# A change to a kernel

A Trainium2 kernel in raw Bass. Each change is traced through the code before it is run; then its result is given, and at the end why.

## The inputs

From the reference program:

~~~python
D_MODEL = 1024
BATCH = 1
SEQ = 512
DEPTH = 2
GRID_W = 64
CTX_LEN = 256
HEAD_DIM = 64
D_MIX = D_MODEL
A_HEADS = D_MIX // (2 * HEAD_DIM)
A_DIM = A_HEADS * HEAD_DIM
B_Q_HEADS = D_MIX // (2 * HEAD_DIM)
B_KV_HEADS = max(1, B_Q_HEADS // 4)
B_Q_DIM = B_Q_HEADS * HEAD_DIM
B_KV_DIM = B_KV_HEADS * HEAD_DIM
C_HEADS = D_MIX // HEAD_DIM
C_DIM = C_HEADS * HEAD_DIM
EVEN_SPLITS = (3 * A_DIM, A_DIM, A_HEADS, A_HEADS, A_HEADS, A_HEADS, B_Q_DIM, B_KV_DIM, B_KV_DIM)
IN_EVEN = sum(EVEN_SPLITS)
IN_ODD = 3 * C_DIM
SHORT_CONV = 3
DELTA_CHUNK = 64
Q_BLOCK = 128
NA_ROWS_MAX = 8
NA_COLS = 16
ROPE_THETA = 10000.0
N_EXPERTS = 16
EXPERT_FF = D_MODEL
EC_CAPACITY = 2
N_EVEN = (DEPTH + 1) // 2
N_ODD = DEPTH // 2
EPS = 1e-6
F32 = jnp.float32
kernel_name = 'hybrid_deltanet_gqa_natten_ecmoe_dit'
~~~

The reference program's inputs, by name, type and shape:

~~~text
x: float32 [1, 512, 1024]
c: float32 [1, 1024]
ctx: float32 [1, 256, 1024]
c_ctx: float32 [1024]
ada_w: float32 [2, 1024, 6144]
ada_b: float32 [2, 6144]
ln1_g: float32 [2, 1024]
ln2_g: float32 [2, 1024]
even_w_in: float32 [1, 1024, 2848]
even_conv_w: float32 [1, 3, 1536]
even_a_log: float32 [1, 2, 8]
even_dt_bias: float32 [1, 2, 8]
even_out_norm_g: float32 [1, 64]
even_q_norm_g: float32 [1, 64]
even_k_norm_g: float32 [1, 64]
even_w_out: float32 [1, 1024, 1024]
odd_w_in: float32 [1, 1024, 3072]
odd_rpb: float32 [1, 16, 15, 31]
odd_w_out: float32 [1, 1024, 1024]
router_w: float32 [2, 1024, 16]
expert_w_gate: float32 [2, 16, 1024, 1024]
expert_w_up: float32 [2, 16, 1024, 1024]
expert_w_down: float32 [2, 16, 1024, 1024]
final_norm_g: float32 [1024]
~~~

## The kernel

This version passes the check below. Parts that the changes do not touch are left out, as marked.

~~~python
from contextlib import ExitStack
import numpy as np
import concourse.bass as bass
from concourse import mybir
from concourse.alu_op_type import AluOpType as ALU
ACT = mybir.ActivationFunctionType
AX = mybir.AxisListType.X
F32 = mybir.dt.float32
P = 128
D = 1024
KT = D // P
CTX, LAT = 256, 512
TOK = CTX + LAT
CT, LT = CTX // P, LAT // P
NT = CT + LT
HD = 64
# ... lines 17 to 98 left out
        self.eng, self.sem, self.count = eng, sem, 0
# ... lines 100 to 109 left out
def bc(ap, shape):
    return ap.broadcast_to(shape)
def build(nc, t, out):
    ctx = ExitStack()
    with ctx:
        def sb(name, words):
            return ctx.enter_context(nc.sbuf_tensor(name + "_sb", [P, words], F32))
        def sem(name):
            return ctx.enter_context(nc.semaphore(name))
        ps = ctx.enter_context(nc.psum_tensor("ps", [P, 8, 512], F32))
        hs = sb("h", NT * D)
        H = hs[:, :].rearrange("p (t d) -> p t d", t=NT)
# ... lines 122 to 134 left out
        AT = scale_t[:, :].rearrange("p (w v k) -> p w v k", w=2, v=2)
        stat_t = sb("stats", 32)
        eps_t = sb("eps", 2)
        EPSC, ONE = eps_t[:, 0:1], eps_t[:, 1:2]
# ... lines 139 to 141 left out
        def region(first, words, pattern=None, **kw):
            assert first + words <= WORK, (first, words, WORK)
            ap = work[:, first:first + words]
            return ap.rearrange(pattern, **kw) if pattern else ap
# ... lines 146 to 153 left out
        def add(kind, *args):
# ... lines 155 to 171 left out
        dve_step, pool_step = sem("dve_step"), sem("pool_step")
# ... lines 173 to 214 left out
        def ada_rows_dve(dve, l, r, bank):
# ... lines 216 to 218 left out
            nc.vector.tensor_tensor(ROWS[:, r, :], ps[:, bank, :], ROWS[:, r, :], ALU.add).then_inc(rows_ok, 1)
# ... lines 220 to 248 left out
        def norm_act(act, n, tiles, junk, ctx_too, w, A, ready):
# ... lines 250 to 258 left out
            nc.scalar.activation(stat_t[:, 8 + tiles[0]:8 + NT], stat_t[:, tiles[0]:NT], ACT.Sqrt,
                                 bias=EPSC, scale=1.0 / D).then_inc(rt_ok, 1)
# ... lines 261 to 264 left out
            for k in range(KT):
                act.wait_ge(tr_ok, KT * runs + k + 1)
                nc.scalar.activation(A[:, k, 0:CTX], ps[:, 2 * (k % 2) + 1, 0:CTX], ACT.Identity,
                                     scale=AT[:, w, 1, k:k + 1], bias=modT[:, 1, 3 * w, k:k + 1]) \
                    .then_inc(ac_ok, 1)
        def norm_dve(dve, n, tiles, xn, w, A, by_column=False):
            runs, tiles0, ctx0 = before(n)
            dve.wait_ge(rt_ok, runs + 1)
            nc.vector.reciprocal(stat_t[:, 16 + tiles[0]:16 + NT], stat_t[:, 8 + tiles[0]:8 + NT]).then_inc(rc_ok, 1)
# ... lines 274 to 281 left out
            for k in range(KT):
# ... lines 283 to 287 left out
                nc.vector.tensor_scalar(dst, src, AT[:, w, 0, k:k + 1], modT[:, 0, 3 * w, k:k + 1],
                                        ALU.mult, ALU.add).then_inc(am_ok, 1)
        def norm_pe(pe, n, tiles, xn, ctx_too):
            runs, tiles0, ctx0 = before(n)
            pe.wait_ge(xn_ok, tiles0 + len(tiles))
            for k in range(KT):
# ... lines 294 to 297 left out
                for tt in tiles:
                    bank, col = (2 * (k % 2) + 1, tt * P) if tt < CT else (2 * (k % 2), (tt - CT) * P)
# ... lines 300 to 310 left out
        ZS = region(11776, NT * 512, "p (t n) -> p t n", t=NT)
# ... lines 312 to 331 left out
        GO = region(30440, 64)
        CW = region(30504, CONV_TILES * 3, "p (c w) -> p c w", w=3)
        YC = H
# ... lines 335 to 391 left out
        def proj_act(act):
            for j in range(NT, 3 * NT):
                tt = j % NT
                projected(act, j // NT, tt)
                if j < 2 * NT:
                    nc.scalar.copy(QKB[:, tt, 0:512], ps[:, j % 4, :]).then_inc(tp_act, 1)
                else:
                    nc.scalar.activation(ZS[:, tt, :], ps[:, j % 4, :], ACT.Silu).then_inc(tp_act, 1)
# ... lines 400 to 409 left out
        def gates_dve(dve, step):
            dve.wait_ge(tp_dve, NT)
            dve.wait_ge(qtp_load, 16 * 7)
            nc.vector.tensor_tensor(v4(LA), AB[:, :, :, 0, :],
                                    bc(DTB.rearrange("p (d h) -> p d h", d=2).unsqueeze(1), [P, NT, 2, 8]),
                                    ALU.add).then_inc(ab_x, 1)
            dve.wait_ge(ab_e, 5)
            step(nc.vector.scalar_tensor_tensor(LA, LA, 0.0, TMPE, ALU.max, ALU.add))
            nc.vector.scalar_tensor_tensor(LA.rearrange("p (t m) -> p t m", t=NT),
                                           LA.rearrange("p (t m) -> p t m", t=NT), -1.0,
                                           bc(ALOG.unsqueeze(1), [P, NT, 16]), ALU.mult, ALU.mult).then_inc(ab_la, 1)
            step(nc.vector.tensor_scalar(v4(TMPG), GB[:, :, :, 1, :], 1.0, None, ALU.add))
            nc.vector.reciprocal(GB[:, :, :, 1, :], v4(TMPG)).then_inc(ab_beta, 1)
# ... lines 423 to 428 left out
        def gates_act(act):
# ... lines 430 to 433 left out
            nc.scalar.activation(TMPE, TMPG, ACT.Exp, scale=-1.0).then_inc(ab_e, 1)
            nc.scalar.activation(ALOG, ALOG, ACT.Exp).then_inc(ab_e, 1)
            nc.scalar.activation(GB[:, :, :, 1, :], AB[:, :, :, 1, :], ACT.Exp, scale=-1.0).then_inc(ab_e, 1)
            act.wait_ge(ab_e, 4)
            nc.scalar.activation(TMPE, TMPE, ACT.Ln, bias=ONE).then_inc(ab_e, 1)
# ... lines 439 to 460 left out
        def bnorm_act(act):
            act.wait_ge(tp_dve, NT)
            act.wait_ge(tp_act, NT)
            for tt in range(NT):
                if tt >= 2:
                    act.wait_ge(bss_ok, tt - 1)
                nc.scalar.activation(SQJ[:, tt % 2, :], QKB[:, tt, :], ACT.Square).then_inc(bsq_ok, 1)
            act.wait_ge(bss_ok, NT)
            nc.scalar.activation(SS[:, 64:124], SS[:, 0:60], ACT.Sqrt, bias=EPSC, scale=1.0 / HD).then_inc(brt_ok, 1)
        def bnorm_dve(dve, step):
            for tt in range(NT):
                dve.wait_ge(bsq_ok, tt + 1)
                nc.vector.tensor_reduce(SS[:, tt * 10:tt * 10 + 10], SQJ[:, tt % 2, :].rearrange(
                    "p (h d) -> p h d", d=HD), AX, ALU.add).then_inc(bss_ok, 1)
# ... lines 475 to 477 left out
            for tt in range(NT):
# ... lines 479 to 495 left out
                nc.vector.tensor_tensor(x2, T[2], T[3], ALU.add).then_inc(bqk_ok, 1)
# ... lines 497 to 514 left out
        def btrans_act(act):
            act.wait_ge(qtp_zero, 1)
            for tt in range(NT):
# ... lines 518 to 520 left out
                nc.scalar.copy(KTB[:, tt * P:(tt + 1) * P], ps[:, 2 * (tt % 2) + 1, 0:P]).then_inc(bqt_act, 1)
# ... lines 522 to 524 left out
        def gqa_pe(pe):
# ... lines 526 to 546 left out
            for n in range(ITEMS):
# ... lines 548 to 554 left out
                for c in range(nk):
                    bank, col = (4 + c // 4, c % 4 * P) if nk > 2 else (4 + c, 0)
# ... lines 557 to 567 left out
        def gqa_dve(dve, step):
# ... lines 569 to 574 left out
            def tile_out(tt):
                dve.wait_ge(gq_exp, 8 * tt + 8)
                nc.vector.reciprocal(RINV[:, 8 * tt:8 * tt + 8], RSUM[:, 8 * tt:8 * tt + 8]).then_inc(gq_rinv, 1)
# ... lines 578 to 584 left out
            for n in range(ITEMS + 1):
                if n < ITEMS:
# ... lines 587 to 589 left out
                    nc.vector.tensor_reduce(NEGM[:, n % 2:n % 2 + 1],
                                            ps[:, 2 * (n % 2):2 * (n % 2) + 2, :].rearrange("p b n -> p (b n)")[:, 0:keys(n)],
                                            AX, ALU.max, negate=True).then_inc(gq_max, 1)
# ... lines 593 to 599 left out
        def gqa_act(act):
            for n in range(ITEMS + 1):
# ... lines 602 to 609 left out
                if n >= 1:
# ... lines 611 to 614 left out
                    if keys(m) > CTX:
                        nc.scalar.copy(PT[:, m % 2, 512:768], ps[:, 5, 0:256]).then_inc(gq_pta, 1)
                    else:
                        nc.scalar.copy(PT[:, m % 2, P:2 * P], ps[:, 5, 0:P]).then_inc(gq_pta, 1)
# ... lines 619 to 624 left out
        def conv_pe(pe):
            def back(c):
# ... lines 627 to 631 left out
                for tt in range(NT):
                    bank, col = (b, (tt - CT) * P) if tt >= CT else (b + 1, tt * P)
# ... lines 634 to 648 left out
        def conv_act(act):
# ... lines 650 to 653 left out
            for c in range(CONV_TILES + 3):
                if c < CONV_TILES:
# ... lines 656 to 658 left out
                    nc.scalar.copy(XS[:, c % 2, 1:1 + CTX], ps[:, 2 * (c % 2) + 1, 0:CTX])
                    nc.scalar.copy(XS[:, c % 2, 2 + CTX:2 + TOK], ps[:, 2 * (c % 2), :]).then_inc(cv_x, 1)
                if 1 <= c <= CONV_TILES:
# ... lines 662 to 665 left out
                    nc.scalar.activation(CC[:, m % 3, 0:CTX], CV[:, m % 2, 0:CTX], ACT.Silu)
                    nc.scalar.activation(CC[:, m % 3, CTX:TOK], CV[:, m % 2, CTX + 1:TOK + 1], ACT.Silu).then_inc(cv_s, 1)
                    if c == CONV_TILES - 1:
                        dnorm_roots_act(act)
                if c >= 3:
                    m = c - 3
                    act.wait_ge(cv_tr, m + 1)
                    nc.scalar.copy(QKVT[:, 0:CT, m * P:(m + 1) * P],
                                   ps[:, 5 + 2 * (m % 2), 0:CTX].rearrange("p (t n) -> p t n", n=P)).then_inc(cv_outa, 1)
                if c == CONV_TILES - 2:
                    dnorm_act(act)
        def conv_dve(dve):
# ... lines 678 to 680 left out
            for g in (0, 1 + CTX, XW - 1):
                last = nc.vector.memset(XS[:, :, g:g + 1], 0.0)
            last.then_inc(cv_zero, 1)
            for c in range(CONV_TILES + 2):
                if c < CONV_TILES:
# ... lines 686 to 690 left out
                    step(nc.vector.scalar_tensor_tensor(y, x[:, 1:n + 1], CW[:, c, 1:2], y, ALU.mult, ALU.add))
                    nc.vector.scalar_tensor_tensor(y, x[:, 2:n + 2], CW[:, c, 2:3], y, ALU.mult, ALU.add).then_inc(cv_c, 1)
                if c >= 2:
                    m = c - 2
                    dve.wait_ge(cv_tr, m + 1)
                    nc.vector.tensor_copy(QKVT[:, CT:NT, m * P:(m + 1) * P],
# ... lines 697 to 699 left out
                elif c == CONV_TILES - 1:
                    dnorm_roots_dve(dve, step)
                    dnorm_scale_dve(dve, 0)
                elif c >= CONV_TILES:
# ... lines 704 to 706 left out
        ORDER = [(0, 0), (1, 1), (1, 0), (0, 1), (2, 0), (5, 1), (3, 0), (4, 1), (4, 0), (3, 1), (5, 0), (2, 1)]
# ... lines 708 to 724 left out
        S = region(30504, 1024, "p (d q n) -> p d q n", d=2, q=4)
        DO = heads(31528, HD)
        ATB = region(5120, 2048, "p (b h n) -> p b h n", b=2, h=8)
        RR, VN = heads(7168, HD), heads(7680, HD)
# ... lines 729 to 734 left out
            return RMS[g % 2]
        def EB(n):
            return EBS[n % 4]
        def attn(i, h):
            if i < FIRST:
# ... lines 740 to 745 stand in the diff
        (dn_e, dn_rb, dn_t, dn_kt, dn_qt, dn_rm, dn_eye, dn_v, dn_wd, dn_lp, dn_la, dn_ld, dn_cp, dn_cd, dn_ktl, dn_ok, dn_ra) = (
            sem("dn_" + n) for n in "e rb t kt qt rm eye v wd lp la ld cp cd ktl ok ra".split())
        GT_, V32_, G64_, VAB_ = range(4)
        def lp(stage, g, t_, d=1):
            return 12 * g + ((t_ + 1, 2 + t_ + 1)[stage] if stage < G64_ else 4 * (stage - 1) + 2 * t_ + d + 1)
        def lv(stage, g, t_):
            return 8 * g + 2 * stage + t_ + 1
        def lv2(stage, t_):
            return 2 * stage + t_ + 1
# ... lines 755 to 776 left out
        def dnorm_act(act):
            act.wait_ge(cv_outd, AK // P)
            act.wait_ge(cv_outa, AK // P)
            for tt in range(NT):
                if tt >= 2:
                    act.wait_ge(head_ss, tt - 1)
                nc.scalar.activation(DJ(tt), QKVT[:, tt, 0:AK].rearrange("p (w n) -> p w n", w=2), ACT.Square).then_inc(head_sq, 1)
        def dnorm_roots_act(act):
            act.wait_ge(head_ss, NT)
            nc.scalar.activation(DSS[:, 1, :], DSS[:, 0, :], ACT.Sqrt, bias=EPSC).then_inc(head_rt, 1)
            nc.scalar.activation(DSILU, EPSC, ACT.Silu)
        def dnorm_sums_dve(dve):
            for tt in range(NT):
                dve.wait_ge(head_sq, tt + 1)
                nc.vector.tensor_reduce(DSS[:, 0, tt * 16:tt * 16 + 16].rearrange("p (w h) -> p w h", w=2),
                                        DJ(tt).rearrange("p w (h d) -> p w h d", d=HD), AX, ALU.add).then_inc(head_ss, 1)
        def dnorm_roots_dve(dve, step):
            dve.wait_ge(head_rt, 1)
            r = DSS[:, 2, :].rearrange("p (t w h) -> p t w h", t=NT, w=2)
            step(nc.vector.reciprocal(DSS[:, 2, :], DSS[:, 1, :]))
            step(nc.vector.tensor_scalar(r[:, :, 0, :], r[:, :, 0, :], HD ** -0.5, None, ALU.mult))
        def dnorm_scale_dve(dve, g):
            dve.wait_ge(cv_outa, AK // P)
            for tt in GROUPS[g]:
                x = QKVT[:, tt, 0:AK].rearrange("p (h d) -> p h d", d=HD)
                nc.vector.tensor_tensor(x, x, bc(DSS[:, 2, tt * 16:tt * 16 + 16].unsqueeze(2), [P, 16, HD]),
# ... lines 803 to 817 left out
        def prep_pe(pe, g):
# ... lines 819 to 822 left out
            elif g == 2:
                pe.wait_ge(dn_ok, FIRST)
            for t_, tt in enumerate(GROUPS[g]):
                if g == 1:
                    pe.wait_ge(dn_rm, muls(0, 2 * t_ + 1))
                for c in range(8):
                    bank = gram_bank(t_, 0) + (1 if c < 4 else 0)
# ... lines 830 to 841 left out
        def levels_pe(pe, g):
# ... lines 843 to 846 left out
            else:
                pe.wait_ge(dn_ok, RUNS[1][1])
# ... lines 849 to 858 left out
            for t_ in range(2):
                n = 2 * g + t_
                pe.wait_ge(dn_la, lv(GT_, g, t_))
                if g == 2:
                    pe.wait_ge(dn_ld, lv2(GT_, t_))
                for d in range(2):
                    s = 2 * t_ + d
                    for h in range(8):
                        o = d * 256 + h * 32
                        for b in range(2):
                            a, c = slice(64 * b, 64 * b + 32), slice(64 * b + 32, 64 * b + 64)
# ... lines 870 to 875 left out
            for t_ in range(2):
                n = 2 * g + t_
                pe.wait_ge(dn_la, lv(V32_, g, t_))
                if g == 2:
                    pe.wait_ge(dn_ld, lv2(V32_, t_))
# ... lines 881 to 889 left out
            for t_ in range(2):
                n = 2 * g + t_
                for d in range(2):
                    s = 2 * t_ + d
                    if g == 2 and d == 1:
                        pe.wait_ge(dn_ld, lv2(G64_, t_))
                    else:
                        pe.wait_ge(dn_la, lv(G64_, g, t_))
# ... lines 898 to 906 left out
        def chunk_first_pe(pe, i):
            tt, d = ORDER[i]
            if i >= 2:
                pe.wait_ge(dn_cd, cd("s", i - 2))
                pe.wait_ge(dn_ok, i - 1)
# ... lines 912 to 917 left out
        def chunks_pe(pe, lo, hi):
# ... lines 919 to 925 left out
            for i in range(lo, hi):
                tt, d = ORDER[i]
# ... lines 928 to 930 left out
                for h in range(8):
                    mm = pe.matmul(ps[:, 4, h * HD:(h + 1) * HD], WX[:, w_slot(tt, d), h, :], RR[:, h, :],
# ... lines 933 to 942 left out
                                   KTL[:, i % 2, 2 * q:2 * q + 2, :].rearrange("p h n -> p (h n)"),
                                   VN[:, 2 * q:2 * q + 2, :].rearrange("p h n -> p (h n)"), start=True, stop=True)
                mm.then_inc(dn_cp, 1)
                pe.wait_ge(dn_back[i % 2], 16 * (i // 2 + 1))
                for h in range(8):
# ... lines 948 to 953 stand in the diff
            levels_pe(pe, 0)
            chunks_pe(pe, *RUNS[0])
            prep_pe(pe, 2)
            levels_pe(pe, 1)
            chunks_pe(pe, *RUNS[1])
            levels_pe(pe, 2)
            chunks_pe(pe, *RUNS[2])
        def decay_act(act, n):
# ... lines 962 to 964 left out
            for h in range(8):
                last = nc.scalar.activation(e[:, h, :], e[:, h, :], ACT.Abs, bias=GB[:, tt, d, 0, h:h + 1], scale=-1.0)
            last.then_inc(dn_e, 1)
            act.wait_ge(dn_e, 2 * n + 1)
            nc.scalar.activation(e, e, ACT.Exp, scale=-1.0).then_inc(dn_e, 1)
        def beta_act(act, n):
            g, (tt, d) = n // 4, PREP[n]
            act.wait_ge(dn_e, 2 * n + 2)
            for h in range(8):
                last = nc.scalar.activation(RM(g)[:, n % 4, h, :], EB(n)[:, h, :], ACT.Copy, scale=GB[:, tt, d, 1, h:h + 1])
            last.then_inc(dn_ra, 1)
        def pack_act(act, g):
            for s in range(4):
                act.wait_ge(dn_rm, 8 * g + s + 1)
                for b in range(4):
                    r = slice(32 * b, 32 * b + 32)
                    last = nc.scalar.copy(packed(s)[r], RM(g)[r, s, :, 32 * b:32 * b + 32])
            last.then_inc(dn_ra, 1)
        def turned_act(act, n):
# ... lines 984 to 986 left out
            nc.scalar.copy(KTR[:, tt].rearrange("p q n -> p (q n)"), ps[:, gram_bank(t_, 0), :]).then_inc(dn_kt, 1)
            nc.scalar.copy(QKVT[:, tt, 0:512], ps[:, gram_bank(t_, 0) + 1, :]).then_inc(dn_qt, 1)
        def pair_psum(rows, bank, d):
            return ps[rows, bank, d * 256:d * 256 + 256].rearrange("p (h n) -> p h n", h=8)
        def diag(v, s):
            return v.rearrange("p (t d h) n -> p d t h n", t=2, d=2)[:, s]
        def levels_act(act, g):
# ... lines 994 to 998 left out
            for b in range(2):
                r = slice(32 * b, 32 * b + 32)
                nc.scalar.copy(t64[r, :, :, 32 * b:32 * b + 32], diag(VLO, 0)[r])
                r = slice(64 + 32 * b, 96 + 32 * b)
                nc.scalar.copy(t64[r, :, :, 32 * b:32 * b + 32], diag(VUP, 1)[r])
            if g < 2:
                act.wait_ge(dn_spill[3], 16 * (g + 2))
            for t_ in range(2):
                act.wait_ge(dn_lp, lp(GT_, g, t_))
                if g < 2:
                    nc.scalar.activation(GT[96:128, t_, :], ps[96:128, LBANK[t_][1], :], ACT.Copy, scale=-1.0)
                nc.scalar.activation(GT[32:64, t_, :], ps[32:64, LBANK[t_][0], :], ACT.Copy, scale=-1.0).then_inc(dn_la, 1)
            act.wait_ge(dn_zero, g // 2 + 1)
            for t_ in range(2):
                act.wait_ge(dn_lp, lp(V32_, g, t_))
                if g < 2:
                    nc.scalar.copy(w[64:96, 0, t_, :, 96:128], pair_psum(slice(64, 96), LBANK[t_][1], 0))
                    nc.scalar.copy(t64[64:96, t_, :, 32:64], pair_psum(slice(64, 96), LBANK[t_][1], 1))
                    nc.scalar.copy(w[96:128, 1, t_, :, 64:96], pair_psum(slice(96, 128), LBANK[t_][1], 1))
# ... lines 1018 to 1029 stand in the diff
                if g < 2:
                    act.wait_ge(dn_lp, lp(VAB_, g, t_, 1))
                    last = nc.scalar.copy(w[64:128, 1, t_, :, 0:64],
                                          ps[64:128, LBANK[t_][1], :].rearrange("p (h n) -> p h n", h=8))
                last.then_inc(dn_la, 1)
        def dn_act(act):
# ... lines 1036 to 1049 left out
            for n in range(8, 12):
                if n == 8:
                    act.wait_ge(dn_lp, lp(G64_, 0, 1, 1))
                decay_act(act, n)
                beta_act(act, n)
            turned_act(act, 4)
            turned_act(act, 5)
# ... lines 1057 to 1062 stand in the diff
                if s % 2 == 0:
                    dve.wait_ge(dn_t, 4 * g + s // 2 + 3)
                if g == 0:
                    dve.wait_ge(dn_rb, n + 1)
                else:
                    dve.wait_ge(dn_ra, 5 * g - 4 + s + 1)
# ... lines 1069 to 1071 left out
            for s in range(4):
                n = 4 * g + s
                d = PREP[n][1]
                step.mark(nc.vector.tensor_tensor(EB(n), EB(n), bc(AMASK[:, d, :].unsqueeze(1), [P, 8, P]), ALU.mult))
# ... lines 1076 to 1079 left out
        class Inverse:
# ... lines 1081 to 1086 left out
            def steps(self, count):
                for j in range(self.done, min(self.done + count, 31)):
                    k = 31 - j
                    o = OUTER[:, 0:k * (j + 1)].rearrange("p (i c) -> p i c", i=k)
                    self.step(nc.vector.tensor_tensor(o, bc(NB[:, j + 1:32, j:j + 1], [P, k, j + 1]),
                                                      bc(WB[:, j:j + 1, 0:j + 1], [P, k, j + 1]), ALU.mult))
# ... lines 1093 to 1103 left out
        def levels_dve(dve, stage):
            g, t64 = 2, T64S[2]
            w = WX[:, w_slots(g):w_slots(g) + 4].rearrange("p (t d) h n -> p d t h n", d=2)
            if stage == V32_:
                dve.wait_ge(dn_zero, g // 2 + 1)
            for t_ in range(2):
                dve.wait_ge(dn_lp, lp(stage, g, t_))
                if stage == GT_:
                    nc.vector.tensor_scalar(GT[96:128, t_, :], ps[96:128, LBANK[t_][1], :], -1.0, None, ALU.mult) \
                        .then_inc(dn_ld, 1)
                elif stage == V32_:
                    nc.vector.tensor_copy(w[64:96, 0, t_, :, 96:128], pair_psum(slice(64, 96), LBANK[t_][1], 0))
                    nc.vector.tensor_copy(t64[64:96, t_, :, 32:64], pair_psum(slice(64, 96), LBANK[t_][1], 1))
                    nc.vector.tensor_copy(w[96:128, 1, t_, :, 64:96], pair_psum(slice(96, 128), LBANK[t_][1], 1)) \
                        .then_inc(dn_ld, 1)
                elif stage == G64_:
# ... lines 1120 to 1124 left out
        def col(v):
            return bc(v.unsqueeze(2), [P, 8, HD])
        def chunk_rest_dve(dve, i, step):
            tt, d = ORDER[i]
            v = QKVT[:, tt, AK:AK + 512].rearrange("p (h n) -> p h n", h=8)
            dve.wait_ge(dn_cp, cp("ks", i))
            step(nc.vector.tensor_tensor(RR, ps[:, i % 2, :].rearrange("p (h n) -> p h n", h=8), col(v4(EG)[:, tt, d, :]),
                                         ALU.mult))
            last = nc.vector.tensor_tensor(RR, v, RR, ALU.subtract)
            if d == 1:
                step(last)
                last = nc.vector.tensor_tensor(RR, RR, col(GB[:, tt, d, 1, :]), ALU.mult)
            last.then_inc(dn_cd, 1)
        def chunk_new_dve(dve, i, step):
            tt, d = ORDER[i]
            dve.wait_ge(dn_cp, cp("x", i))
            x = ps[:, 4, :].rearrange("p (h n) -> p h n", h=8)
            if d == 0:
                nc.vector.tensor_tensor(VN, x, col(GB[:, tt, d, 1, :]), ALU.mult).then_inc(dn_cd, 1)
# ... lines 1144 to 1147 left out
            step(nc.vector.tensor_tensor(s8, s8, col(v4(EGL)[:, tt, d, :]), ALU.mult))
        def chunk_end_dve(dve, i, step):
            tt, d = ORDER[i]
            dve.wait_ge(dn_cp, cp("sm", i))
            for par in range(2):
                r = slice(64 * par, 64 * par + 64)
                last = nc.vector.tensor_tensor(S[r, d, :, r], S[r, d, :, r],
                                               ps[r, 5, :].rearrange("p (q n) -> p q n", q=4)[:, :, r], ALU.add)
            last.then_inc(dn_cd, 1)
            step(nc.vector.tensor_tensor(DO, ps[:, 2 + i % 2, :].rearrange("p (h n) -> p h n", h=8),
                                         col(v4(EG)[:, tt, d, :]), ALU.mult))
            dve.wait_ge(dn_cp, cp("av", i))
            o = YC[:, tt, 0:512]
            flat = DO.rearrange("p h n -> p (h n)")
            if tt not in [a for a, _ in ORDER[:i]]:
                nc.vector.tensor_tensor(o, ps[:, 6 + i % 2, :], flat, ALU.add).then_inc(dn_ok, 1)
            else:
                step(nc.vector.tensor_tensor(flat, ps[:, 6 + i % 2, :], flat, ALU.add))
                nc.vector.tensor_tensor(o, flat, o, ALU.add).then_inc(dn_ok, 1)
        def chunks_dve(dve, run, step, inverse, between):
            lo, hi = RUNS[run]
            dve.wait_ge(dn_la, lv(VAB_, run, 1))
            chunk_rest_dve(dve, lo, step)
            for i in range(lo, hi):
                inverse.steps(between)
                chunk_new_dve(dve, i, step)
# ... lines 1174 to 1180 stand in the diff
            inverse.end()
            for g in range(2):
                prep_dve(dve, g + 1, step)
                inverse = Inverse(dve, g + 1, step)
                levels_zero_dve(dve, g)
                inverse.steps(24 if g == 0 else 27)
                chunks_dve(dve, g, step, inverse, 1)
                inverse.end()
# ... lines 1189 to 1194 stand in the diff
                pool.wait_ge(dn_v, 3 * g - 1)
            nc.gpsimd.memset(WB.rearrange("p i c -> p (i c)"), 0.0).then_inc(dn_eye, 1)
            pool.wait_ge(dn_eye, 2 * g + 1)
            flat = WB.rearrange("p i c -> p (i c)")
            first = flat[:, 0:32]
            nc.gpsimd.memset(bass.AP(first.tensor, first.offset, [first.ap[0], [33, 32]]), 1.0).then_inc(dn_eye, 1)
        def beta_pool(pool, n):
            tt, d = PREP[n]
            pool.wait_ge(dn_e, 2 * n + 2)
            nc.gpsimd.tensor_tensor(RM(0)[:, n], EB(n), bc(GB[:, tt, d, 1, :].unsqueeze(2), [P, 8, P]), ALU.mult) \
                .then_inc(dn_rb, 1)
        def levels_pool(pool, g):
# ... lines 1207 to 1210 left out
            for b in range(4):
                r = slice(32 * b, 32 * b + 32)
# ... lines 1213 to 1215 left out
        def keys_pool(pool, i):
            tt, d = ORDER[i]
# ... lines 1218 to 1225 left out
            nc.gpsimd.tensor_tensor(KTL[:, i % 2], k, col(v4(EK)[:, tt, d, :]), ALU.mult).then_inc(dn_ktl, 1)
        def zero_pool(first):
            nc.gpsimd.memset(ring_t[:, first * 1024:(first + 4) * 1024], 0.0).then_inc(dn_zero, 1)
        def dn_pool(pool):
# ... lines 1230 to 1244 left out
            pool.wait_ge(dn_lp, lp(G64_, 1, 1, 1))
# ... lines 1246 to 1249 left out
        def dn_sync(sp):
# ... lines 1251 to 1254 left out
            def decay(n):
                tt, d = PREP[n]
                if n == 11:
                    sp.wait_ge(dn_lp, lp(V32_, 0, 1))
# ... lines 1259 to 1270 left out
            def back(i):
# ... lines 1272 to 1276 left out
                sp.dma_start(to, attn_rows[PREP.index(ORDER[i])].rearrange("p (t n) -> p t n", t=2)) \
# ... lines 1278 to 1283 left out
            spill_group(1)
            sp.wait_ge(dn_la, lv(VAB_, 0, 1))
            for i in range(FIRST):
                back(i)
            spill_group(2)
# ... lines 1289 to 1341 stand in the diff
                if j >= 4:
                    pe.wait_ge(ok_sem, base + j - 3)
                c = ycols(tt)
                for k in range(KT):
                    w = landed(pe, u0 + k)
# ... lines 1347 to 1352 left out
        def outproj_dve(dve, u0, tiles, mm_sem, prod_sem, ok_sem, w, PROD, base=0):
            n = 2 * len(tiles)
            for j in range(n + 1):
                if j < n:
# ... lines 1357 to 1361 left out
                    v = 1 if tt < CT else 0
                    nc.vector.tensor_tensor(PROD[:, j % 4, :], ps[:, 4 + j % 4, :], GATE[:, w, v, half * 512:half * 512 + 512],
                                            ALU.mult).then_inc(ok_sem, 1)
                if j >= 1:
# ... lines 1366 to 1368 left out
                    nc.vector.tensor_tensor(hh, hh, PROD[:, (j - 1) % 4, :], ALU.add).then_inc(prod_sem, 1)
# ... lines 1370 to 1392 left out
        AFFC = region(30040, CT * 48, "p (t e) -> p t e", t=CT)
        ROWS0 = region(29128, LAT)
        C0 = 32
        LT4 = region(13312, TOK, "p (t n) -> p t n", t=NT)
# ... lines 1397 to 1402 left out
        def tiles_of(l):
            return range(NT) if l == 0 else range(CT, NT)
        def logits_pe(pe, l, half):
            if half == 0:
                pe.wait_ge(mo["wr"], 16 * (l + 1))
            spans = [(4, LO, LAT)] + ([(5, 0, CTX)] if l == 0 else [])
            for bank, first, n in spans:
                for j in range(4):
# ... lines 1411 to 1413 left out
                    mm = pe.matmul(ps[32 * j:32 * j + 32, bank, 0:n], w, AM[:, k, first:first + n],
# ... lines 1415 to 1417 left out
        def pick_pe(pe, l):
# ... lines 1419 to 1423 left out
            for i, tt in enumerate(tiles_of(l)):
# ... lines 1425 to 1441 left out
        def pick_act(act, l):
            t0 = tiles_of(l)[0]
            if l == 0:
                act.wait_ge(mo["lg"], 1)
                nc.scalar.copy(LT4[:, 0:CT, :].rearrange("p t n -> p (t n)"), ps[:, 5, 0:CTX]).then_inc(lg_ctx, 1)
# ... lines 1447 to 1457 left out
        def pick_dve(dve, l, step):
# ... lines 1459 to 1461 left out
            nc.vector.tensor_copy(LT4[:, CT:NT, :].rearrange("p t n -> p (t n)"), ps[:, 4, 0:LAT]).then_inc(lg_lat, 1)
# ... lines 1463 to 1519 left out
            nc.vector.tensor_scalar(TOKH[0:CAP_L, :], ps[0:CAP_L, 4, 0:NE], float(-CTX), None, ALU.add).then_inc(mo["sg"], 1)
        def rows_sync(sp, l):
            for n, i in enumerate(tiles_of(l)):
                sp.wait_ge(op_x, OP0 * l + 2 * n + 2)
# ... lines 1524 to 1615 left out
        def moe_act(act, l, u0):
            def tokens(p):
                if l == 0:
                    act.wait_ge(mp["x_mm"], turned(l, p) + 1)
                    for k in range(KT):
                        last = nc.scalar.activation(XSC[:, k, :], ps[:, 4, k * 64:(k + 1) * 64], ACT.Identity,
                                                    scale=AT[:, 1, 1, k:k + 1], bias=modT[:, 1, 3, k:k + 1])
# ... lines 1623 to 1636 left out
            act.dma_start(H[:, CT:NT, :], hl_rows.rearrange("(t p) d -> p t d", p=P)).then_inc(mp["back"], 16)
            if l == 0:
                act.wait_ge(mp["addc"], 32 * NPAIR)
                act.dma_start(H[:, 0:CT, :], hc_rows.rearrange("(t p) d -> p t d", p=P)).then_inc(mp["back"], 16)
# ... lines 1641 to 1675 left out
        def moe_pool(pool, l):
# ... lines 1677 to 1682 left out
            if l == 0:
                pool.wait_ge(op_x, 1)
# ... lines 1685 to 1693 left out
            for p in range(NPAIR):
# ... lines 1695 to 1698 left out
                for e in range(2):
# ... lines 1700 to 1703 left out
                    if l == 0:
                        r = slice(2 * CAP_C * e, 2 * CAP_C * e + 2 * CAP_C)
                        pool.wait_ge(mp["yc"], p + 1) if e == 0 else pool.wait_ge(mp["addc"], 32 * p + 16)
                        pool.indirect_dma_start(hc_rows.rearrange("t (n d) -> (t n) d", n=2),
                                                at(TOKX[0:2 * CAP_C, 2 * p + e:2 * p + e + 1]), YC0[r], None,
                                                compute_op=ALU.add).then_inc(mp["addc"], 16)
# ... lines 1710 to 1715 left out
        def first_rows(sp, l, more):
            if more:
                sp.wait_ge(op_x, OP0 * l + 1)
# ... lines 1719 to 1800 left out
        def oproj_act(act):
# ... lines 1802 to 1808 left out
            for m in range(7):
# ... lines 1810 to 1813 left out
                nc.scalar.copy(VO[:, m, 512:1024], ps[:, 2 * (m % 2) + 1, :]).then_inc(o_ac, 1)
# ... lines 1815 to 1871 left out
        def oatt_dve(dve, step):
            def heads_out(g):
                dve.wait_ge(gq_exp, GB0 + 8 * g + 8)
                nc.vector.reciprocal(OINV[:, 8 * g:8 * g + 8], OSUM[:, 8 * g:8 * g + 8]).then_inc(gq_rinv, 1)
# ... lines 1876 to 1879 left out
                nc.vector.tensor_tensor(OB[:, g % 2, :].rearrange("p (h d) -> p h d", d=HD),
                                        ps[:, 5 + g % 2, :].rearrange("p (h d) -> p h d", d=HD),
                                        bc(OINV[:, 8 * g:8 * g + 8].unsqueeze(2), [P, 8, HD]), ALU.mult).then_inc(gq_o, 1)
# ... lines 1883 to 1910 left out
        def oatt_act(act):
            act.wait_ge(w_free, U_OV + KT)
            for n in range(OITEMS + 1):
# ... lines 1914 to 1919 left out
                if n >= 1:
# ... lines 1921 to 1924 left out
                    nc.scalar.copy(OPT[:, m % 2, :], ps[:, 3 + m % 2, :]).then_inc(gq_pta, 1)
        def odd_pe(pe):
# ... lines 1927 to 1932 left out
            def ycols(tt):
                pe.wait_ge(o_yc, OITEMS // 8 + tt - CT + 1)
                return lambda k: YR[:, k, (tt - CT) * P:(tt - CT + 1) * P]
            outproj_pe(pe, U_OUT1, list(range(CT, NT)), ycols, op_mm, op_ok, OP0)
        def odd_dve(dve, step):
# ... lines 1938 to 1946 left out
            dve.wait_ge(op_x, OP0 + 2 * LT)
# ... lines 1948 to 1953 left out
        def odd_pool(pool):
# ... lines 1955 to 1958 left out
            for q in range(OITEMS // 4):
# ... lines 1960 to 1963 left out
                pool.dma_start(BIAS[:, q % 4], t["bias"][kind, :, 4 * (q % 4):4 * (q % 4) + 4, :]).then_inc(o_bias[q % 4], 16)
        FIN = region(0, LT * D, "p (t d) -> p t d", t=LT)
        def final_act(act):
# ... lines 1967 to 1973 left out
            nc.scalar.activation(stat_t[:, 8:8 + LT], stat_t[:, 0:LT], ACT.Sqrt, bias=EPSC, scale=1.0 / D).then_inc(rt_ok, 1)
        def final_dve(dve):
            dve.wait_ge(rt_ok, 5)
            dve.wait_ge(fin_in, 16)
            nc.vector.reciprocal(stat_t[:, 16:16 + LT], stat_t[:, 8:8 + LT]).then_inc(rc_ok, 1)
# ... lines 1979 to 1983 left out
        def stream_units(sp, lo, hi):
            for u in range(lo, hi):
# ... lines 1986 to 1989 left out
                if kind == "ada":
                    l, n = args
                    sp.dma_start(slot, ada_unit(l, n)[0]).then_inc(sig, 16)
                    if (l, n) == (0, 4):
                        sp.dma_start(H[:, 0:CT, :], t["ctx"].rearrange("(t p) d -> p t d", p=P)).then_inc(x_in, 16)
                        sp.dma_start(H[:, CT:NT, :], t["x"].rearrange("(t p) d -> p t d", p=P)).then_inc(x_in, 16)
                    if (l, n) == (0, 4):
# ... lines 1997 to 2000 left out
                        sp.dma_start(GAIN[:, 0:512].rearrange("p (h d) -> p h d", d=HD),
                                     t["gq"].partition_broadcast(P).unsqueeze(1).broadcast_to([P, 8, HD])).then_inc(qtp_load, 16)
                        sp.dma_start(GAIN[:, 512:640].rearrange("p (h d) -> p h d", d=HD),
                                     t["gk"].partition_broadcast(P).unsqueeze(1).broadcast_to([P, 2, HD])).then_inc(qtp_load, 16)
                        sp.dma_start(ROPE, t["rope"].rearrange("p (t w c) -> p t w c", t=LT, w=2)).then_inc(qtp_load, 16)
                        sp.dma_start(CW, t["cw"].rearrange("p (c w) -> p c w", w=3)).then_inc(qtp_load, 16)
                elif kind == "blk":
# ... lines 2008 to 2010 left out
                elif kind == "conv":
                    sp.dma_start(slot, t["wconv"][args[0]]).then_inc(sig, 16)
                elif kind in ("wout0", "wout1", "wv"):
# ... lines 2014 to 2037 left out
        def _(pe):
# ... lines 2039 to 2061 left out
            pe.wait_ge(yt_ok, KT)
            pe.wait_ge(yt_oka, KT)
            outproj_pe(pe, U_OUT0, list(range(NT)), lambda tt: lambda k: YT[:, k, tt * P:(tt + 1) * P], op_mm, op_ok)
# ... lines 2065 to 2068 left out
            norm_pe(pe, "n2_1", range(CT, NT), XM, False)
# ... lines 2070 to 2072 left out
        def _(dve):
            step = Chain(dve, dve_step)
            nc.vector.memset(EPSC, EPS)
            nc.vector.memset(ONE, 1.0).then_inc(dve_eps, 1)
            nc.vector.memset(A[:, :, CTX:LO], 0.0)
# ... lines 2078 to 2080 left out
            ada_finish_dve(dve, 0, step)
            norm_dve(dve, "n1_0", range(NT), XN, 0, A)
            proj_dve(dve)
            gates_dve(dve, step)
            bnorm_dve(dve, step)
            btrans_dve(dve)
# ... lines 2087 to 2093 stand in the diff
            dve.wait_ge(op_x, 2 * NT)
            norm_dve(dve, "n2_0", range(NT), XM, 1, AM)
            pick_dve(dve, 0, step)
            moe_dve(dve, 0, U_MOE[0])
            odd_dve(dve, step)
            norm_dve(dve, "n2_1", range(CT, NT), XM, 1, AM)
# ... lines 2100 to 2103 left out
        def _(act):
# ... lines 2105 to 2111 left out
            proj_act(act)
            gates_act(act)
            bnorm_act(act)
            ada_finish_act(act, 0)
            btrans_act(act)
# ... lines 2117 to 2123 stand in the diff
            pick_act(act, 0)
            moe_act(act, 0, U_MOE[0])
            odd_act(act)
            norm_act(act, "n2_1", range(CT, NT), MJ, False, 1, AM,
                     lambda act, i: act.wait_ge(op_x, OP0 + 2 * i + 2))
# ... lines 2129 to 2132 left out
        def _(pool):
# ... lines 2134 to 2143 left out
            pool.wait_ge(yt_tr, KT)
            pool.dma_start(H[:, 0:CT, :], t["ctx"].rearrange("(t p) d -> p t d", p=P)).then_inc(h_back, 16)
            pool.dma_start(H[:, CT:NT, :], t["x"].rearrange("(t p) d -> p t d", p=P)).then_inc(h_back, 16)
# ... lines 2147 to 2151 left out
            pool.wait_ge(op_mm, OP0)
# ... lines 2153 to 2165 left out
~~~

## The check

Each version is built for the chip and then run in the instruction-level simulator with its race detector on. The run must end, and the outputs must be finite and agree with the reference within bounds. A version can fail by a data race, a semaphore race, a deadlock, NaN or inf, wrong values, a read of memory that it has not written, or a refusal by the build. The simulator fills memory that was never written with NaN and refuses most reads of bytes that still belong to an earlier tile. The race detector takes semaphore waits and drains, with what follows from them, as order. Queue order serves between TensorE's matmuls and transposes, except in the row-tile case below; on another engine it does not order a compute instruction's write after an earlier compute instruction's read, whatever the distance. It also counts as data races, when nothing orders them, two engines on one PSUM bank and 32-partition quadrant, reads included; two matmuls from different row tiles of one tiling mode into one bank and quadrant; and two Pool instructions in which different Q7 cores both read or both write the same 16 partitions, the cores being counted from each operand's start partition. A wait on an engine's compute instruction covers its earlier compute instructions. Most reads of SBUF or PSUM bytes last written under another tensor's name are refused, padding included.

## Change 1, to the kernel above

~~~diff
--- before.py
+++ after.py
@@ -740,6 +740,7 @@
                 return H[:, 2 + 2 * (i % 2) + h // 4, h % 4 * P:(h % 4 + 1) * P]
             return ATB[:, i % 2, h, :]
         head_sq, head_ss, head_rt = (sem("head_" + n) for n in "sq ss rt".split())
+        og_ok = sem("og_ok")
         dn_qk, dn_zero, dn_masks, dn_step = (sem("dn_" + n) for n in "qk zero masks step".split())
         dn_grow, dn_spill = ([sem(f"dn_{n}{b}") for b in range(4)] for n in ("grow", "spill"))
         dn_back = [sem(f"dn_back{b}") for b in range(2)]
@@ -948,6 +949,32 @@
                     mm = pe.matmul(ps[:, 6 + i % 2, h * HD:(h + 1) * HD], attn(i, h), VN[:, h, :],
                                    start=True, stop=True)
                 mm.then_inc(dn_cp, 1)
+        GATED = [1, 0, 4, 3, 5, 2]
+        GATED_AT = [2, 3, 8, 9, 10, 11]
+        OJ = region(9216, 1024, "p (b n) -> p b n", b=2)
+        OSS = region(30116, 3 * 48, "p (w n) -> p w n", w=3)
+        def gate_square_act(act, j):
+            act.wait_ge(dn_ok, GATED_AT[j] + 1)
+            if j >= 2:
+                act.wait_ge(head_ss, NT + j - 1)
+            nc.scalar.activation(OJ[:, j % 2, :], YC[:, GATED[j], 0:512], ACT.Square).then_inc(head_sq, 1)
+        def gate_root_act(act, j):
+            c = slice(8 * GATED[j], 8 * GATED[j] + 8)
+            act.wait_ge(head_ss, NT + j + 1)
+            nc.scalar.activation(OSS[:, 1, c], OSS[:, 0, c], ACT.Sqrt, bias=EPSC, scale=1.0 / HD).then_inc(head_rt, 1)
+        def gate_sum_dve(dve, j):
+            c = slice(8 * GATED[j], 8 * GATED[j] + 8)
+            dve.wait_ge(head_sq, NT + j + 1)
+            nc.vector.tensor_reduce(OSS[:, 0, c], OJ[:, j % 2, :].rearrange("p (h d) -> p h d", d=HD), AX, ALU.add) \
+                .then_inc(head_ss, 1)
+        def gate_dve(dve, j, step):
+            tt = GATED[j]
+            c = slice(8 * tt, 8 * tt + 8)
+            dve.wait_ge(head_rt, 1 + j + 1)
+            step(nc.vector.reciprocal(OSS[:, 2, c], OSS[:, 1, c]))
+            o = YC[:, tt, 0:512].rearrange("p (h d) -> p h d", d=HD)
+            step(nc.vector.tensor_tensor(o, o, bc(OSS[:, 2, c].unsqueeze(2), [P, 8, HD]), ALU.mult))
+            nc.vector.tensor_tensor(YC[:, tt, 0:512], YC[:, tt, 0:512], ZS[:, tt, :], ALU.mult).then_inc(og_ok, 1)
         def dn_pe(pe):
             prep_pe(pe, 0)
             prep_pe(pe, 1)
@@ -1018,12 +1045,18 @@
                 nc.scalar.copy(w[0:32, 0, t_, :, 32:64], pair_psum(slice(0, 32), LBANK[t_][0], 0))
                 nc.scalar.copy(t64[32:64, t_, :, 0:32], pair_psum(slice(32, 64), LBANK[t_][0], 0))
                 nc.scalar.copy(w[32:64, 1, t_, :, 0:32], pair_psum(slice(32, 64), LBANK[t_][0], 1)).then_inc(dn_la, 1)
+            if g == 2:
+                gate_square_act(act, 0)
+                gate_square_act(act, 1)
             for t_ in range(2):
                 for d in range(2 if g < 2 else 1):
                     act.wait_ge(dn_lp, lp(G64_, g, t_, d))
                     last = nc.scalar.activation(g64(g, 2 * t_ + d)[64:128].rearrange("p h n -> p (h n)"),
                                                 ps[64:128, LBANK[t_][d], :], ACT.Copy, scale=-1.0)
                 last.then_inc(dn_la, 1)
+            if g == 2:
+                gate_root_act(act, 0)
+                gate_root_act(act, 1)
             for t_ in range(2):
                 act.wait_ge(dn_lp, lp(VAB_, g, t_, 0))
                 last = nc.scalar.copy(w[0:64, 0, t_, :, 64:128], ps[0:64, LBANK[t_][0], :].rearrange("p (h n) -> p h n", h=8))
@@ -1057,6 +1090,9 @@
             pack_act(act, 2)
             levels_act(act, 1)
             levels_act(act, 2)
+            for j in range(2, NT):
+                gate_square_act(act, j)
+                gate_root_act(act, j)
         def prep_dve(dve, g, step):
             for s in range(4):
                 n = 4 * g + s
@@ -1174,7 +1210,15 @@
                 if i + 1 < hi:
                     chunk_rest_dve(dve, i + 1, step)
                 inverse.steps(between)
+                if i >= 10:
+                    gate_dve(dve, i - 8, step)
+                if i >= 9:
+                    gate_sum_dve(dve, i - 7)
                 chunk_end_dve(dve, i, step)
+            if run == 2:
+                gate_dve(dve, 4, step)
+                gate_sum_dve(dve, 5)
+                gate_dve(dve, 5, step)
         def dn_dve(dve, step):
             prep_dve(dve, 0, step)
             inverse = Inverse(dve, 0, step)
@@ -1189,6 +1233,15 @@
             levels_zero_dve(dve, 2)
             for stage in range(4):
                 levels_dve(dve, stage)
+                if stage == GT_:
+                    zs = ZS.rearrange("p t (h d) -> p (t h) d", d=HD)
+                    step(nc.vector.tensor_tensor(zs, zs, bc(GO.unsqueeze(1), [P, NT * 8, HD]), ALU.mult))
+                elif stage == V32_:
+                    gate_sum_dve(dve, 0)
+                    gate_sum_dve(dve, 1)
+                elif stage == G64_:
+                    gate_dve(dve, 0, step)
+                    gate_dve(dve, 1, step)
             chunks_dve(dve, 2, step, inverse, 0)
         def eye_pool(pool, g):
             if g > 0:
@@ -1289,53 +1342,30 @@
             for i in range(FIRST, 12):
                 back(i)
             sp.wait_ge(dn_cp, cp("x", 11))
-        og_ok, yt_tr, yt_ok, yt_oka, h_back, op_mm, op_ok, op_x = (sem(n) for n in (
-            "og_ok", "yt_tr", "yt_ok", "yt_oka", "h_back", "op_mm", "op_ok", "op_x"))
-        OJ = region(6400, 1024, "p (b n) -> p b n", b=2)
-        OSS = region(7424, 3 * 48, "p (w n) -> p w n", w=3)
+        yt_tr, yt_ok, yt_oka, h_back, op_mm, op_ok, op_x = (sem(n) for n in (
+            "yt_tr", "yt_ok", "yt_oka", "h_back", "op_mm", "op_ok", "op_x"))
+        YT_ORDER = [4, 5, 6, 7, 0, 1, 2, 3]
         YT = region(0, KT * TOK, "p (k t) -> p k t", k=KT)
         PROD = region(16200, 4 * 512, "p (b n) -> p b n", b=4)
-        def gated_act(act):
-            for tt in range(NT):
-                if tt == 0:
-                    act.wait_ge(dn_ok, len(ORDER))
-                if tt >= 2:
-                    act.wait_ge(head_ss, NT + tt - 1)
-                nc.scalar.activation(OJ[:, tt % 2, :], YC[:, tt, 0:512], ACT.Square).then_inc(head_sq, 1)
-            act.wait_ge(head_ss, 2 * NT)
-            nc.scalar.activation(OSS[:, 1, :], OSS[:, 0, :], ACT.Sqrt, bias=EPSC, scale=1.0 / HD).then_inc(head_rt, 1)
-        def gated_dve(dve, step):
-            for tt in range(NT):
-                dve.wait_ge(head_sq, NT + tt + 1)
-                nc.vector.tensor_reduce(OSS[:, 0, tt * 8:tt * 8 + 8], OJ[:, tt % 2, :].rearrange("p (h d) -> p h d", d=HD),
-                                        AX, ALU.add).then_inc(head_ss, 1)
-            dve.wait_ge(head_rt, 2)
-            step(nc.vector.reciprocal(OSS[:, 2, :], OSS[:, 1, :]))
-            zs = ZS.rearrange("p t (h d) -> p (t h) d", d=HD)
-            step(nc.vector.tensor_tensor(zs, zs, bc(GO.unsqueeze(1), [P, NT * 8, HD]), ALU.mult))
-            for tt in range(NT):
-                o = YC[:, tt, 0:512].rearrange("p (h d) -> p h d", d=HD)
-                step(nc.vector.tensor_tensor(o, o, bc(OSS[:, 2, tt * 8:tt * 8 + 8].unsqueeze(2), [P, 8, HD]), ALU.mult))
-                nc.vector.tensor_tensor(YC[:, tt, 0:512], YC[:, tt, 0:512], ZS[:, tt, :], ALU.mult).then_inc(og_ok, 1)
         def yt_pe(pe):
-            pe.wait_ge(og_ok, NT)
-            for k in range(KT):
-                if k >= 2:
-                    pe.wait_ge(yt_ok, k - 1)
-                    pe.wait_ge(yt_oka, k - 1)
+            for n, k in enumerate(YT_ORDER):
+                if k == 0:
+                    pe.wait_ge(og_ok, NT)
+                if n >= 2:
+                    pe.wait_ge(yt_ok, n - 1)
+                    pe.wait_ge(yt_oka, n - 1)
                 for tt in range(NT):
-                    bank, col = (2 * (k % 2) + 1, tt * P) if tt < CT else (2 * (k % 2), (tt - CT) * P)
+                    bank, col = (2 * (n % 2) + 1, tt * P) if tt < CT else (2 * (n % 2), (tt - CT) * P)
                     tr = pe.transpose(ps[:, bank, col:col + P], YC[:, tt, k * P:(k + 1) * P], IDENT)
                 tr.then_inc(yt_tr, 1)
         def yt_dve(dve):
-            for k in range(KT):
-                dve.wait_ge(yt_tr, k + 1)
-                nc.vector.tensor_copy(YT[:, k, CTX:TOK], ps[:, 2 * (k % 2), :]).then_inc(yt_ok, 1)
+            for n, k in enumerate(YT_ORDER):
+                dve.wait_ge(yt_tr, n + 1)
+                nc.vector.tensor_copy(YT[:, k, CTX:TOK], ps[:, 2 * (n % 2), :]).then_inc(yt_ok, 1)
         def yt_act(act):
-            act.wait_ge(og_ok, NT)
-            for k in range(KT):
-                act.wait_ge(yt_tr, k + 1)
-                nc.scalar.copy(YT[:, k, 0:CTX], ps[:, 2 * (k % 2) + 1, 0:CTX]).then_inc(yt_oka, 1)
+            for n, k in enumerate(YT_ORDER):
+                act.wait_ge(yt_tr, n + 1)
+                nc.scalar.copy(YT[:, k, 0:CTX], ps[:, 2 * (n % 2) + 1, 0:CTX]).then_inc(yt_oka, 1)
         def outproj_pe(pe, u0, tiles, ycols, mm_sem, ok_sem, base=0):
             for j in range(2 * len(tiles)):
                 tt, half = tiles[j // 2], j % 2
@@ -2087,7 +2117,6 @@
             gqa_dve(dve, step)
             conv_dve(dve)
             dn_dve(dve, step)
-            gated_dve(dve, step)
             yt_dve(dve)
             dve.wait_ge(h_back, 32)
             outproj_dve(dve, U_OUT0, list(range(NT)), op_mm, op_x, op_ok, 0, PROD)
@@ -2117,7 +2146,6 @@
             gqa_act(act)
             conv_act(act)
             dn_act(act)
-            gated_act(act)
             yt_act(act)
             norm_act(act, "n2_0", range(NT), MJ, True, 1, AM,
                      lambda act, i: act.wait_ge(op_x, 2 * i + 2))
~~~

### Trace

1. The diff, hunk by hunk.
 - `og_ok` is created earlier, beside `head_*`.
 - New `GATED`, `GATED_AT`, `OJ` (words 9216..10240), `OSS` (30116..30260) and per-tile gate helpers using `head_sq`, `head_ss`, `head_rt`, `dn_ok`, `og_ok`, on `YC[:, tt, 0:512]` and `ZS`.
 - `levels_act` at g = 2: squares 0 and 1 after V32, roots 0 and 1 after G64.
 - `dn_act`: squares and roots 2..5 after `levels_act(2)`.
 - `chunks_dve`: sums and gates from i = 9, and a tail for run 2.
 - `dn_dve`: `ZS` scaled after GT, sums after V32, gates after G64.
 - `gated_act` and `gated_dve` go. `yt_*` walk `YT_ORDER`, banks come from position `n`, and `og_ok` is awaited only at k = 0.
 - Both calls of the removed functions go.

2. Does `GATED_AT` name the last visit? `ORDER` visits tile 1 at 1 and 2, tile 0 at 0 and 3, 4 at 7 and 8, 3 at 6 and 9, 5 at 5 and 10, 2 at 4 and 11. Last visits for `[1,0,4,3,5,2]` are `[2,3,8,9,10,11]`. `act.wait_ge(dn_ok, GATED_AT[j] + 1)` therefore waits for the final write of each tile.

3. Counts. The earlier norm leaves `head_sq` = 6, `head_ss` = 6, `head_rt` = 1. Square j takes `head_sq` to 7 + j, as `NT + j + 1` asks. Sum j takes `head_ss` to 7 + j, as the root asks. Root j takes `head_rt` to 2 + j, matching `1 + j + 1`. Each semaphore has one incrementing engine here. `head_rt` now ends at 7 instead of 2; no printed later line waits on it.

4. Is there a deadlock at g = 2? ACT finishes its V32 copies, then squares 0 and 1 (`dn_ok` 3 and 4, long met). DVE increments `dn_ld` for V32, then sums 0 and 1 wait for `head_sq` 7 and 8. PE's G64 needs V32 increments from both, all issued before these waits. ACT root 0 needs `head_ss` 7, already coming from DVE. Gate 0 on DVE needs `head_rt` 2, which follows ACT's G64 work. No cycle.

5. Run 2, taking lo = 6 (`RUNS` is not printed). At i = 9 sum 2 needs square 2, which needs `dn_ok` 9, i.e. chunk 8 ended. At i = 10 gate 2 needs root 2, which needs sum 2 from the previous trip; sum 3 needs `dn_ok` 10. At i = 11 gate 3 and sum 4 need chunks 9 and 10. The tail does gate 4, sum 5 (`dn_ok` 12) and gate 5. ACT's order square 2, root 2, square 3 and so on agrees with this.

6. Reuse of `OJ`. Square 2 waits `head_ss` 7, so sum 0 has read slot 0; square 5 waits 10, so sum 3 has read slot 1. On DVE, the reciprocal and the first product are wrapped in `step`, which closes read-after-write. `YC` written by gate j was read by square j, which precedes root j on ACT, and `head_rt` covers it.

7. What lies under `OJ` and `OSS` earlier? The lines placing neighbours there are left out. `AFFC` (30040..30136) overlaps `OSS`, but belongs to the later routing stage. The old `OSS` at 7424 lay inside `RR` (7168..7680), so moving it fits with the new timing. `ZS` scaling reads `GO` (30440..30504), just short of `S` at 30504; DVE waited for `qtp_load` 112 before. These stay undecided only where lines are missing.

8. `yt_act` lost `act.wait_ge(og_ok, NT)`. Its first writes are `YT[:, 4, 0:CTX]`, words 3072..3328; k = 6 and 7 reach words up to 6144 over `ATB` at 5120. Could another engine still use that? `yt_tr` covers PE's chunk matmuls, which precede the transposes. ACT itself has passed `head_ss` 12 for root 5, so chunk 11 is over on DVE; only gate 5 can remain, and it touches `OSS`, `YC` and `ZS`. Closed.

9. `yt_pe` lost `pe.wait_ge(og_ok, NT)` ahead of its first transpose. The new loop waits for `og_ok` only `if k == 0`, which is n = 4, and for `yt_ok` only from n = 2. So n = 0 (k = 4, banks 0 and 1) and n = 1 (k = 5, banks 2 and 3) issue with no wait.
 - Source columns for k = 4..7 are 512..1023 of `YC`; the gates write 0..511, so the inputs do not overlap.
 - Bank 1 was last read by `chunk_rest_dve(11)`, and bank 2 by `chunk_end_dve(10)`. Both precede `chunk_new_dve(11)` on DVE, whose `VN` PE consumes; the wait itself is in an unprinted line, but it must exist for `VN`.
 - Bank 3: `chunk_end_dve(11)` does `step(nc.vector.tensor_tensor(DO, ps[:, 2 + i % 2, :]...` with 2 + 11 % 2 = 3.

10. What orders that read before the transposes of k = 5 into bank 3 (`2 * (n % 2) + 1` for tt 0 and 1)? In `chunks_pe`, after the state matmul for i = 11 come `pe.wait_ge(dn_back[i % 2], ...)`, a DMA wait, then the `attn` matmuls into bank 7, then `mm.then_inc(dn_cp, 1)`, and the function ends. The DVE read comes after its `last.then_inc(dn_cd, 1)`, so even that increment would not cover it. The increment covering it is the twelfth `dn_ok`; PE's `dn_ok` wait for chunk 11 in `chunk_first_pe` is `i - 1` = 10. The removed `og_ok` wait used to close this.

11. Does DVE happen to be earlier? At i = 11 it first runs gate 3 and sum 4, then waits for the state matmul, adds two halves of `S`, and only then reads bank 3. PE needs just the `attn` matmuls and six transposes to reach n = 1. No semaphore bounds either side. The Trainium skill's PSUM page says that a TensorE write and a VectorE read in one bank and quadrant must be kept apart by a semaphore, since the hardware does not arbitrate. Lines 2039 to 2061 around the `yt_pe` call are not printed; the diff adds no wait there.

12. Remaining: `yt_ok >= n - 1` and `yt_oka >= n - 1` match the new positions; n = 2 reuses banks 0 and 1 after both copies of n = 0. DVE enters `yt_dve` after all its gates. Nothing else breaks.

13. Weighing: the gate pipeline's counts close, and no deadlock shows. The fault expected is the unordered pair on PSUM bank 3, DVE's `DO` read of chunk 11 against PE's transposes for k = 5. It is missing order on every schedule, so the race detector should report it; a wrong `DO` in tile 2 would only be a consequence. The forecast is a data race.

Verdict before the run: it fails with a data race (chance of passing: 8 in 100).

### Result

The version failed with a data race.

~~~text
PsumBankConflict: PSUM bank conflict (core 0): PE WRITE(ps) and the earlier DVE READ(ps) both use PSUM bank 3, partitions 0-31, and nothing orders them: the earlier instruction is DVE instruction #668 and engine PE is only synchronized with DVE instructions through #660.
Prior Instruction I-11853 : DVE TensorTensor out=[dt.float32@work_sb_set+31528:[[32161, 128], [1, 512]]] in=[dt.float32@ps_set+1536:[[4096, 128], [1, 512]], dt.float32@work_sb_set+15560:[[32161, 128], [1, 8], [0, 64]]] op=AluOpType.mult  update:S[dve_step]++1
Current Instruction I-4106 :  PE Matmult out=[dt.float32@ps_set+1536:[[4096, 128], [1, 128]]] in=[dt.float32@base_sb_set:[[321, 128], [1, 128]], dt.float32@h_sb_set+640:[[6144, 128], [1, 128]]] start_tensor_calc=True stop_tensor_calc=True is_transpose=True tile_size=(128, 128) tile_position=(0, 0) 
~~~

## Trying a fix

Steps 9 to 11 found it. DVE #668 is the `DO` product of chunk 11 reading bank 3 (`ps_set+1536`); PE, synchronized only through #660, writes that bank from `h_sb_set+640`, tile 0 of k = 5, at n = 1. The twelfth `dn_ok` must come first.

~~~diff
--- before.py
+++ after.py
@@ -1350,4 +1350,6 @@
         def yt_pe(pe):
             for n, k in enumerate(YT_ORDER):
+                if n == 1:
+                    pe.wait_ge(dn_ok, len(ORDER))
                 if k == 0:
                     pe.wait_ge(og_ok, NT)
~~~

The twelfth `dn_ok` follows the `DO` read on DVE, so waiting for it at n = 1 orders bank 3, while n = 0 stays free. DVE reaches that increment after PE's `attn` matmuls without needing a transpose, so no cycle arises, and 12 is the final count. The last gates still overlap the transposes of k = 4 to 7. The remaining risk is an unprinted neighbour of `OJ`, `OSS` or `YT`; most of the gate work ran before the report. Chance of passing: 88 in 100.

The patched version passed the check.

The run confirms that the twelfth `dn_ok` at n = 1 closes the fault, with no other reported; the patched version was not run on a chip. This is a cure. It gives up starting k = 5 before chunk 11 ends; a wait at the head of `yt_pe` would hold k = 4 too. The forecast's "overlap the transposes of k = 4 to 7" is false: k = 6 needs `yt_ok` 1, which follows gate 5 on DVE.

## Why change 1 failed

The deciding rule, in the check and the PSUM page, is that a TensorE write and a VectorE read of one bank and quadrant need an order between them. In the kernel before the change, `pe.wait_ge(og_ok, NT)` headed `yt_pe`, and those increments followed every chunk on DVE.

A chip can be harmed too: an overlap raises `PSUM_COLLISION`, and transposes that come first replace 256 of the 512 columns of chunk 11's data in that bank (not run).

The trace in hindsight. The verdict before the run was right. Steps 9 to 11 decided it.

One false detail is in step 8: for `yt_act`, "k = 6 and 7 reach words up to 6144 over `ATB` at 5120". ACT copies only `0:CTX`, so k = 6 ends at 4864 and k = 7 covers 5376 to 5632. Of ACT's copies only k = 7 meets `ATB`, and 6144 is the end of DVE's copy for k = 7. The closure through `head_ss` 12 holds.

Step 5 assumed lo = 6, and step 7 left the neighbours of `OJ` and `OSS` open. Step 9 inferred an unprinted `VN` wait, which "through #660" supports. Step 11's unprinted lines held no saving wait. The patched version's pass settles step 7's doubt for the check.

To carry over. When a wait at the head of a PE loop is moved to a later trip because the early trips do not need its data, check which earlier reads and writes by other engines in the PSUM banks those trips write were ordered only by that wait.
